# A change to a kernel

A Trainium2 kernel in raw Bass. Each change is traced through the code before it is run; then its result is given, and at the end why.

## The inputs

From the reference program:

~~~python
D_MODEL = 1024
BATCH = 1
SEQ = 256
DEPTH = 2
CHUNK = 64
Q_BLOCK = 128
EPS = 1e-6
NEG_INF = -1e30
GM_WIDTH = 512
GM_GROUPS = 4
GM_CH = GM_WIDTH // GM_GROUPS
GM_SPAN = 128
MLA_HEADS = 4
MLA_Q_RANK = 256
MLA_KV_RANK = 128
MLA_NOPE = 128
MLA_ROPE = 64
MLA_V = 128
ROPE_THETA = 10000.0
DIFF_HEADS = 4
DIFF_HEAD = 64
DIFF_V = 2 * DIFF_HEAD
REL_BUCKETS = 32
REL_MAX_DIST = 128
N_BRANCH = 3
BRANCH_WIDTH = 512
FFN_DENSE = 2816
N_EXPERTS = 8
TOP_K = 2
FFN_EXPERT = 3584
N_DENSE = (DEPTH + 1) // 2
N_MOE = DEPTH // 2
A_COLS = 2 * GM_WIDTH
C_Q_COLS = DIFF_HEADS * 2 * DIFF_HEAD
C_K_COLS = DIFF_HEADS * 2 * DIFF_HEAD
C_V_COLS = DIFF_HEADS * DIFF_V
IN_SIZES = (A_COLS, MLA_Q_RANK, MLA_KV_RANK, MLA_ROPE, C_Q_COLS, C_K_COLS, C_V_COLS)
IN_SPLITS = tuple(int(v) for v in np.cumsum(IN_SIZES)[:-1])
IN_WIDTH = int(sum(IN_SIZES))
kernel_name = 'hybrid_gmlp_mla_diffattn_moe_encoder'
~~~

The reference program's inputs, by name, type and shape:

~~~text
x: float32 [1, 256, 1024]
g_mix: float32 [2, 1024]
w_in: float32 [2, 1024, 3008]
gm_ln_g: float32 [2, 512]
gm_ln_b: float32 [2, 512]
gm_w_s: float32 [2, 4, 128, 128]
gm_b_s: float32 [2, 4, 128]
mla_g_cq: float32 [2, 256]
mla_g_ckv: float32 [2, 128]
mla_w_uq: float32 [2, 256, 768]
mla_w_ukv: float32 [2, 128, 1024]
diff_lq1: float32 [2, 64]
diff_lk1: float32 [2, 64]
diff_lq2: float32 [2, 64]
diff_lk2: float32 [2, 64]
diff_g_sub: float32 [2, 128]
rel_bias: float32 [32, 4]
w_gate: float32 [2, 3, 1024, 1024]
b_gate: float32 [2, 3, 1024]
w_branch: float32 [2, 3, 512, 1024]
w_o: float32 [2, 1024, 1024]
g_ffn: float32 [2, 1024]
ffn_w1: float32 [1, 1024, 2816]
ffn_w3: float32 [1, 1024, 2816]
ffn_w2: float32 [1, 2816, 1024]
moe_router: float32 [1, 1024, 8]
moe_w1: float32 [1, 8, 1024, 3584]
moe_w3: float32 [1, 8, 1024, 3584]
moe_w2: float32 [1, 8, 3584, 1024]
g_final: float32 [1024]
~~~

## The kernel

This version passes the check below. Parts that the changes do not touch are left out, as marked.

~~~python
import math
from contextlib import ExitStack
import concourse.bass as bass
from concourse import mybir
F32 = mybir.dt.float32
F32R = mybir.dt.float32r
I32 = mybir.dt.int32
ALU = mybir.AluOpType
ACT = mybir.ActivationFunctionType
AX = mybir.AxisListType
P = 128
TOKENS, D, DEPTH = 256, 1024, 2
NB = TOKENS // P
KD = D // P
# ... lines 15 to 17 left out
HEADS = 4
GM = 512
QR, KVR, NOPE, ROPE, VD = 256, 128, 128, 64, 128
HD = 64
QC = NOPE + ROPE
CW = QR + KVR + ROPE
FD, FE, NE = 2816, 3584, 8
MLA_SCALE = float(NOPE + ROPE) ** -0.5
DIFF_SCALE = float(HD) ** -0.5
BUCKETS, MAX_DIST = 32, 128
SCORE = P + TOKENS
SLOT = P
EXTRA = 2 * TOKENS // (SLOT + 1)
SLOTS = NE + EXTRA
# ... lines 32 to 40 left out
ORDER = [(p, m, q) for p, m in ((0, 0), (0, 1), (1, 0), (1, 1), (0, 2), (2, 0), (2, 1), (1, 2), (3, 0), (3, 1), (2, 2), (3, 2))
# ... lines 42 to 45 left out
    return max(n for n, (p2, m2, _) in enumerate(ORDER) if (p2, m2) == (p, m))
# ... lines 47 to 53 left out
EARLY = 2
# ... lines 55 to 63 left out
R_FFN = R_MIX + DEPTH * KD
# ... lines 65 to 69 left out
ROWS = R_BS + DEPTH * 4
G_ROUTE = R_FFN + KD
T_ID = 0
# ... lines 73 to 82 left out
MIX_UNITS = 34
G_DQ, G_DK, G_C, G_DV, G_V, G_U = range(6)
G_GATES = [6, 7, 8, 9, 10, 13]
G_BRS = [11, 12, 14, 15, 16, 17]
G_O = 18
MIX_GROUPS = 20
BR_READS = [(1, 1), (0, 1), (0, 2), (1, 2), (0, 3), (1, 3)]
RAW, HI = 4, 3
FSTEPS = -(-FD // 512)
FFN_UNITS = 6 * FSTEPS
LAYER0_UNITS = MIX_UNITS + FFN_UNITS
def group_units(g):
    if g >= G_O:
        return [MIX_UNITS - 4 + g - G_O, MIX_UNITS - 2 + g - G_O]
    first = sum(1 if i in G_BRS else 2 for i in range(g))
    return [first] if g in G_BRS else [first, first + 1]
def last_unit(g):
    return group_units(g)[-1]
MIX_USES = (
# ... lines 102 to 105 left out
    + [("BA0", 0), ("BA1", 1), ("AT0", 2), ("AT1", 3), ("AV0", 0), ("AT2", 2), ("AT3", 3)]
    + [("AV1", 1), ("PT0", 2), ("PT1", 3), ("PV0", 0), ("PT2", 2), ("PT3", 3)]
    + [("PV1", 1), ("DT0", 2), ("DT1", 3)]
)
USES = (
    [(("init", "TV"), 0)]
    + [((0, n), b) for n, b in MIX_USES]
    + [((1, n), b) for n, b in MIX_USES]
)
def nth_use(key):
    at = [k for k, _ in USES].index(key)
    bank = USES[at][1]
    return bank, sum(b == bank for _, b in USES[:at + 1])
def lambda_init(layer):
    return 0.8 - 0.6 * math.exp(-0.3 * layer)
def encoder(nc, ins, out):
    ctx = ExitStack()
    with ctx:
        arena_bytes = 212480
        base = -(-nc.sbuf_base // 512) * 512
        ctx.enter_context(nc.sbuf_tensor("arena", [P, arena_bytes // 4], F32))
        def at(name, offset, shape, dtype=F32):
            size = 4
            for n in shape[1:]:
                size *= n
            assert offset + size <= arena_bytes, name
            return nc.alloc_sbuf_tensor_at(name, shape, dtype, offset=base + offset)
        place = [0]
        def keep(name, shape, dtype=F32):
            size = 4
            for n in shape[1:]:
                size *= n
            t = at(name, place[0], shape, dtype)
            place[0] += -(-size // 32) * 32
            return t
        X = keep("X", [P, NB, D])
        over_xn = place[0]
        xn = keep("xn", [P, NB, D])
        over_h = place[0]
        hhi = keep("hhi", [P, KD, TOKENS], F32R)
        hlo = keep("hlo", [P, KD, TOKENS], F32R)
        hT = at("hT", over_h, [P, KD, TOKENS])
# ... lines 148 to 151 left out
        pcol = keep("pcol", [P, ROWS])
# ... lines 153 to 162 left out
        nrs = keep("nrs", [P, 5, NB])
        st = keep("st", [P, 18, 8])
        rt = keep("rt", [P, KD, NE])
        place[0] = -(-place[0] // 512) * 512
# ... lines 167 to 170 left out
        wlo = [w(f"wlo{i}", 8192 * i, [P, 4, 512], F32R) for i in range(RAW)]
        whi = [w(f"whi{i}", 8192 * (RAW + i), [P, 4, 512], F32R) for i in range(HI)]
# ... lines 173 to 182 left out
        tv = w("tv", o + 4096, [HEADS, 2 * TOKENS - 1])
# ... lines 184 to 190 left out
        rb = w("rb", o + 2560, [BUCKETS, HEADS])
# ... lines 192 to 194 left out
        onehot = w("onehot", o + 2048, [BUCKETS, 2 * TOKENS - 1])
# ... lines 196 to 241 left out
        hehi = w("hehi", o, [P, KD, SLOT], F32R)
        helo = w("helo", o + 4096, [P, KD, SLOT], F32R)
        Gm = w("Gm", o + 8192, [P, NB, SLOT])
# ... lines 245 to 250 left out
        xs = xn[:, 0, :]
        last_hi = at("last_hi", over_xn + 4096, [P, 4, SLOT], F32R)
        last_lo = at("last_lo", over_xn + 6144, [P, 4, SLOT], F32R)
        place[0] = work + o
        lgT = keep("lgT", [NE, TOKENS])
# ... lines 256 to 259 left out
        sel = keep("sel", [P, NB, NE])
# ... lines 261 to 275 left out
        metai = keep("metai", [P, EXTRA + 2], I32)
# ... lines 277 to 285 stand in the diff
        row0 = keep("row0", [P, NE])
# ... lines 287 to 294 left out
        big = [ctx.enter_context(nc.psum_tensor(f"big{i}", [P, 2, 512], F32)) for i in range(2)]
        small = ctx.enter_context(nc.psum_tensor("small", [P, 4, 512], F32))
        def sem(name):
            return ctx.enter_context(nc.semaphore(name))
        x_in = [sem(f"x_in{b}") for b in range(NB)]
        cols_in = sem("cols_in")
        tab_in = sem("tab_in")
        ident_in = sem("ident_in")
        cold_ready = sem("cold_ready")
        rel_in = sem("rel_in")
        lqk_in = sem("lqk_in")
        bias_row = sem("bias_row")
        bias_out = sem("bias_out")
        bias_in = sem("bias_in")
        mix_in = sem("mix_in")
        raw_in = [sem(f"raw_in{i}") for i in range(RAW)]
        hi_ready = sem("hi_ready")
        lo_ready = sem("lo_ready")
        unit_done = sem("unit_done")
        filled = [sem(f"filled{i}") for i in range(4)]
        freed = [sem(f"freed{i}") for i in range(4)]
# ... lines 316 to 319 left out
        x_ready = sem("x_ready")
        ss_ready = sem("ss_ready")
        var_ready = sem("var_ready")
        sd_ready = sem("sd_ready")
# ... lines 324 to 330 stand in the diff
        first_block = sem("first_block")
# ... lines 332 to 360 left out
        mlo_ready = sem("mlo_ready")
        fsil_ready = sem("fsil_ready")
        fh_ready = sem("fh_ready")
# ... lines 364 to 370 stand in the diff
        lgt_ready = sem("lgt_ready")
        logits_turned = sem("logits_turned")
        logits_done = sem("logits_done")
        counts_read = sem("counts_read")
        lmax_ready = sem("lmax_ready")
# ... lines 376 to 381 stand in the diff
        elo_ready = sem("elo_ready")
# ... lines 383 to 395 left out
        gather_done = sem("gather_done")
        he_ready = sem("he_ready")
# ... lines 398 to 402 left out
        hehi_ready = sem("hehi_ready")
# ... lines 404 to 416 left out
        w_in, w_gate, w_branch, w_o = ins["w_in"], ins["w_gate"], ins["w_branch"], ins["w_o"]
# ... lines 418 to 444 left out
        units = [(mixer_unit(0, u), 4, CW if u in (4, 5) else 512) for u in range(MIX_UNITS)]
# ... lines 446 to 452 left out
        NU = len(units)
# ... lines 454 to 469 left out
        def group_end(l, g):
            return l * LAYER0_UNITS + last_unit(g) + 1
# ... lines 472 to 475 left out
        def _(sp):
            for b in range(NB):
                sp.dma_start(X[:, b, :], ins["x"][0, b * P:(b + 1) * P, :]).then_inc(x_in[b], 16)
# ... lines 479 to 488 stand in the diff
            def expert_unit(e, n):
# ... lines 490 to 523 left out
        def _(pool):
            pool.dma_start(rb[:, :], ins["rel_bias"]).then_inc(rel_in, 16)
            pool.dma_start(onehot[:, :], ins["onehot"]).then_inc(rel_in, 16)
            def middle_weights(l):
                row = ins["gm_ln_g"][l:l + 1, :].to_broadcast([P, GM])
                pool.dma_start(lng[:, :], row).then_inc(mix_in, 16)
                row = ins["gm_ln_b"][l:l + 1, :].to_broadcast([P, GM])
                pool.dma_start(lnb[:, :], row).then_inc(mix_in, 16)
                pool.dma_start(wuq[:, :, :], ins["mla_w_uq"][l].rearrange("(k p) n -> p k n", p=P)).then_inc(mix_in, 16)
                pool.dma_start(wukv[:, :], ins["mla_w_ukv"][l]).then_inc(mix_in, 16)
                pool.dma_start(wsr[:, :, :], ins["gm_w_s"][l].rearrange("g p q -> p g q")).then_inc(mix_in, 16)
            pool.wait_ge(raw_in[1], 16)
            for i, name in enumerate(("diff_lq1", "diff_lk1", "diff_lq2", "diff_lk2")):
                src = ins[name].rearrange("(a l) d -> a (l d)", a=1).to_broadcast([P, DEPTH * HD])
                pool.dma_start(lqk[:, i, :], src).then_inc(lqk_in, 16)
            pool.dma_start(rt[:, :, :], ins["moe_router"][0].rearrange("(k p) e -> p k e", p=P)).then_inc(router_in, 16)
            middle_weights(0)
            pool.wait_ge(freed[0], 1)
            pool.dma_start(bias_line[:, :], tv[:, :]).then_inc(bias_row, 16)
            pool.wait_ge(bias_row, 16)
            line = bass.AP(bias_line, 0, [[0, P], [1, skew_row]])
            pool.dma_start(skew[:, :], line).then_inc(bias_out, 16)
            pool.wait_ge(bias_out, 16)
            width = 2 * TOKENS - 1
            for b, (c, keys) in enumerate(((0, P), (P, TOKENS))):
                src = bass.AP(skew, TOKENS - 1 - b * P, [[skew_row - 1, P], [width, HEADS], [1, keys]])
                pool.dma_start(bmask[:, :, c:c + keys], src).then_inc(bias_in, 16)
            pool.wait_ge(x_ready, 4)
# ... lines 552 to 580 stand in the diff
            pool.tensor_tensor(mark[:, :], eps[:, :], eps[:, :], ALU.add).then_inc(marked, 1)
            pool.wait_ge(routed, 1)
# ... lines 583 to 589 stand in the diff
                pool.wait_ge(y_ready, s)
                pool.tensor_tensor(mark[:, :], eps[:, :], eps[:, :], ALU.add).then_inc(marked, 1)
                pool.dma_start(y_all[bass.ds(SLOT * (s - 1), SLOT), :], ysb[:, :]).then_inc(y_out, 16)
            pool.wait_ge(marked, 2 * last + 1)
            pool.wait_ge(y_out, 16 * (last + 1))
            pool.tensor_tensor(mark[:, :], eps[:, :], eps[:, :], ALU.add).then_inc(marked, 1)
            for i in range(2 * NB):
# ... lines 597 to 604 left out
                pool.tensor_tensor(X[:, b, :], X[:, b, :], ysb[:, :], ALU.add).then_inc(early_added, 1)
        LQK_LOADS = 4
        MIX_LOADS = 5
        BLOCK_COLS = ((0, P), (P, TOKENS))
        def norm_place(n, k):
# ... lines 610 to 619 stand in the diff
        def _(act):
            split = [0]
            def split_to(n):
                while split[0] <= min(n, NU - 1):
                    u = split[0]
                    _, kt, cols = units[u]
                    act.wait_ge(raw_in[u % RAW], 16 * (u // RAW + 1))
                    if u >= HI:
                        act.wait_ge(unit_done, u - HI + 1)
                    act.activation(whi[u % HI][:, 0:kt, 0:cols], raw[u % RAW][:, 0:kt, 0:cols],
                                   ACT.Copy).then_inc(hi_ready, 1)
                    split[0] += 1
# ... lines 632 to 794 left out
            act.dma_start(pcol[:, :], ins["columns"]).then_inc(cols_in, 16)
# ... lines 796 to 799 left out
            def unit_hi(s, n):
                act.wait_ge(eraw_in[n % RING], 16 * (UNITS // RING * s + n // RING + 1))
                if not (isinstance(s, int) and s == 0 and n < EHI):
# ... lines 803 to 811 stand in the diff
                    act.activation(ysb[:, 0:512], small[0:SLOT, 0, :], ACT.Copy).then_inc(y_half, 1)
                act.wait_ge(eunit_done, UNITS * s + UNITS)
                if last_one:
                    act.activation(ysb[:, 512:1024], small[0:SLOT, 1, :], ACT.Copy).then_inc(y_half, 1)
                    return
                act.activation(ysb[:, :], flat2(small[0:SLOT, 0:2, :]), ACT.Copy).then_inc(y_ready, 1)
            def turned(s, t):
                act.wait_ge(hid_turned, HE * s + t + 1)
                hi, _ = turn_tiles(t)
                act.activation(hi.rearrange("p a n -> p (a n)"), small[:, turn_bank(t), :], ACT.Copy).then_inc(ahi_ready, 1)
            def slot(s, first=False):
                for n in range(UNITS):
                    if first and n == EHI - 1:
# ... lines 825 to 833 stand in the diff
                            i = act.activation(ex[:, b, :], lg[:, b, :], ACT.Exp, bias=lmax[:, b:b + 1],
                                               scale=nrs[:, 3, b:b + 1])
# ... lines 836 to 853 left out
                    if n == GATES_TURNED + 2 and first:
                        act.wait_ge(gt_done, 1)
                        act.activation(GT[:, :, :].rearrange("j b t -> j (b t)"), small[0:SLOT, 2, 0:NB * P],
                                       ACT.Copy).then_inc(gt_ready, 1)
# ... lines 858 to 887 stand in the diff
            with act.Fori(1, last + 1) as s:
# ... lines 889 to 896 left out
            for i in range(4):
                b, half = divmod(i, 2)
                act.wait_ge(spread_added, i + 1)
                part = slice(512 * half, 512 * half + 512)
# ... lines 901 to 910 left out
        def _(dve):
# ... lines 912 to 917 left out
            def split_to(n):
                while split[0] <= min(n, NU - 1):
                    u = split[0]
                    _, kt, cols = units[u]
                    dve.wait_ge(hi_ready, u + 1)
                    dve.tensor_tensor(wlo[u % RAW][:, 0:kt, 0:cols], raw[u % RAW][:, 0:kt, 0:cols],
                                      whi[u % HI][:, 0:kt, 0:cols].bitcast(F32), ALU.subtract).then_inc(lo_ready, 1)
                    split[0] += 1
# ... lines 926 to 955 left out
            def wait_filled(l, use):
                bank, n = nth_use((l, use))
                dve.wait_ge(filled[bank], n)
                return bank
# ... lines 960 to 985 left out
            def unit_lo(s, n):
                dve.wait_ge(ehi_ready, UNITS * s + n + 1)
                dve.tensor_tensor(elo[n % RING][:, :], eraw[n % RING][:, :],
                                  ehi[HI_OF[n]][:, :].bitcast(F32), ALU.subtract).then_inc(elo_ready, 1)
            def mixer(l):
                u0 = l * LAYER0_UNITS
                norm(2 * l, R_MIX + KD * l)
                if l == 0:
                    split_to(3)
                    bank = wait_filled("init", "TV")
                    dve.tensor_copy(tv[:, :], small[0:HEADS, bank, 0:2 * TOKENS - 1]).then_inc(freed[bank], 1)
                    for i in range(DEPTH):
                        dve.tensor_scalar(gsub[:, i:i + 1], pcol[:, R_SUB + i:R_SUB + i + 1], 1.0 - lambda_init(i), None, ALU.mult)
                    dve.tensor_scalar(bgh[:, :], pcol[:, R_BG:R_BG + DEPTH * 3 * KD], 0.5, None, ALU.mult).then_inc(pcol_ready, 1)
                    dve.wait_ge(lqk_in, 16 * LQK_LOADS)
                    for i in range(DEPTH):
                        for j in range(2):
                            part = slice(HD * i, HD * i + HD)
# ... lines 1004 to 1165 left out
                for i in range(2, 6):
                    split_to(u0 + last_unit(G_BRS[i]) + 2)
                    branch(i)
                    if i >= 4:
                        half = i - 4
                        part = slice(4 * half, 4 * half + 4)
                        dve.wait_ge(mhi_ready, 2 * l + half + 1)
                        dve.scalar_tensor_tensor(hlo[:, part, :], merged[:, part, :], 0.5, hhi[:, part, :].bitcast(F32),
                                                 ALU.mult, ALU.subtract).then_inc(mlo_ready, 1)
                split_to(u0 + MIX_UNITS)
                if l:
# ... lines 1177 to 1193 stand in the diff
                    b = ffn_base(f)
                    nt = ffn_width(f) // P
# ... lines 1196 to 1198 left out
                    dve.wait_ge(unit_done, b + 4)
# ... lines 1200 to 1207 left out
                for half in range(2):
                    for b in range(NB):
# ... lines 1210 to 1213 left out
                        part = X[:, b, 512 * half:512 * half + 512]
                        dve.tensor_tensor(part, part, small[:, 2 * b + half, :], ALU.add).then_inc(x_ready, 1)
# ... lines 1216 to 1220 left out
            own(dve.memset(mmask[0:CHUNK, SCORE - CHUNK:SCORE], MASKED))
# ... lines 1222 to 1233 stand in the diff
            mine = bc(lg[:, :, :], 3, [P, NB, NE, NE])
# ... lines 1235 to 1254 left out
            def gated():
# ... lines 1256 to 1259 left out
                own(dve.tensor_reduce(in_last[:, :, :], of_last[:, :, :, :], AX.X, ALU.add))
                for b in range(NB):
                    i = dve.tensor_scalar(Gg[:, b, :], iota, in_last[:, 0, b:b + 1], in_last[:, 1, b:b + 1],
# ... lines 1263 to 1271 stand in the diff
                own(dve.tensor_tensor(ex[:, :, :], ex[:, :, :], sel[:, :, :], ALU.mult))
                own(dve.tensor_reduce(lsum[:, :], ex[:, :, :], AX.X, ALU.add))
# ... lines 1274 to 1304 left out
            def destinations():
# ... lines 1306 to 1319 left out
                own(i)
# ... lines 1321 to 1334 stand in the diff
                dve.tensor_tensor(lo.rearrange("p a n -> p (a n)"), small[:, turn_bank(t), :],
                                  hi.rearrange("p a n -> p (a n)").bitcast(F32), ALU.subtract).then_inc(alo_ready, 1)
            def slot(s, first=False):
                for n in range(UNITS):
# ... lines 1339 to 1350 left out
                    for p in range(PAIRS):
                        if n == unit_end(p, 1) + 3:
                            dve.wait_ge(eunit_done, UNITS * s + unit_end(p, 1) + 1)
                            dve.wait_ge(sil_done, PAIRS * s + p + 1)
                            cols = slice(0, pair_width(p))
                            dve.tensor_tensor(hid[:, cols], hid[:, cols], flat2(big[1][0:SLOT, :, :])[:, cols],
# ... lines 1357 to 1364 stand in the diff
            slot(0, first=True)
            dve.wait_ge(routed, 1)
            last = dve.value_load(metai[0:1, EXTRA:EXTRA + 1], min_val=NE - 1, max_val=SLOTS - 1)
# ... lines 1368 to 1374 left out
            for i in range(4):
                b, half = divmod(i, 2)
                dve.wait_ge(spread_done, i + 1)
                part = X[:, b, 512 * half:512 * half + 512]
# ... lines 1379 to 1391 left out
        def _(pe):
            ident = tab[:, T_ID:T_ID + P]
            def mm3(o, sh, sl, mh, ml, start, stop, **kw):
                pe.matmul(o, sh, mh, start=start, stop=False, **kw)
                pe.matmul(o, sh, ml, start=False, stop=False, **kw)
                return pe.matmul(o, sl, mh, start=False, stop=stop, **kw)
            def token_unit(u, outs, ahi, alo, k0, first, last, tell=False):
                _, kt, cols = units[u]
                pe.wait_ge(lo_ready, u + 1)
                for b in range(NB):
                    for k in range(kt):
                        i = mm3(outs[b][:, 0:cols], ahi[:, k0 + k, b * P:b * P + P], alo[:, k0 + k, b * P:b * P + P],
                                whi[u % HI][:, k, 0:cols], wlo[u % RAW][:, k, 0:cols],
                                first and k == 0, last and k == kt - 1)
# ... lines 1406 to 1411 stand in the diff
                for n in range(cols // P):
                    for k in range(kt):
                        if lows is not None and n == 0:
                            pe.wait_ge(norm_lo, lows + k + 1)
                        i = mm3(big[pr][:, n // 2, 256 * (n % 2):256 * (n % 2) + 256],
                                whi[u % HI][:, k, n * P:n * P + P], wlo[u % RAW][:, k, n * P:n * P + P],
                                ahi[:, k0 + k, :], alo[:, k0 + k, :],
                                first and k == 0 and n % 2 == 0, last and k == kt - 1, skip_group_check=True)
                i.then_inc(unit_done, 1)
            def features(l, g, lows=None, after=None):
# ... lines 1422 to 1429 stand in the diff
                for j in range(2):
                    token_unit(l * LAYER0_UNITS + last_unit(g) - 1 + j, [big[g % 2][:, b, :] for b in range(NB)],
                               hhi, hlo, 4 * j, j == 0, j == 1)
            def branch(l, i):
                feature_unit(l * LAYER0_UNITS + last_unit(G_BRS[i]), G_BRS[i] % 2, bhi[i // 2], blo[i // 2], 0, True, True)
            def turn(o, src, n=P):
                return pe.transpose(o, src, ident[0:n, 0:n])
            def take(l, use):
                bank, n = nth_use((l, use))
                if n > 1:
                    pe.wait_ge(freed[bank], n - 1)
                return bank
            def wait_out(l, *uses):
                for use in uses:
                    bank, n = nth_use((l, use))
                    pe.wait_ge(freed[bank], n)
            def busy(count, o=small[:, 3, :]):
                for _ in range(count):
                    pe.matmul(o, ident, tab[:, 0:512], start=True, stop=True)
# ... lines 1449 to 1485 left out
            def diff_values(l, j):
# ... lines 1487 to 1494 left out
                m.then_inc(filled[bank], 1)
            def mla_values(l, j):
                bank = take(l, f"PV{j}")
                for hh in range(2):
                    h = 2 * j + hh
                    wait_out(l, f"PT{h}")
                    for b, kb, c in PIECES:
                        col = (2 * hh + b) * P
# ... lines 1503 to 1508 stand in the diff
                    bank = take("init", "TV")
# ... lines 1510 to 1515 stand in the diff
                if l == 0:
                    pe.wait_ge(tab_in, 16)
                features(l, G_DK)
                pe.wait_ge(qd_ready, l + 1)
                tokens(l, G_C)
# ... lines 1521 to 1626 left out
                branch(l, 4)
# ... lines 1628 to 1633 stand in the diff
                        pe.wait_ge(mlo_ready, 2 * l + j + 1)
                        token_unit(l * LAYER0_UNITS + group_units(g)[j], [big[g % 2][:, b, :] for b in range(NB)],
                                   hhi, hlo, 4 * j, j == 0, j == 1, tell=bool(j))
# ... lines 1637 to 1654 left out
            for _ in range(5):
                pe.matmul(small[:, 2, :], cold[:, 0:P], cold[:, :], start=True, stop=True)
            pe.wait_ge(ident_in, 16)
# ... lines 1658 to 1675 stand in the diff
            i.then_inc(logits_turned, 1)
            busy(2)
            pe.wait_ge(sel_ready, 1)
# ... lines 1679 to 1699 stand in the diff
                        pe.wait_ge(alo_ready, HE * s + (HE if p == PAIRS - 1 else 2 * p + 1 + q // 2))
                        if n == unit_end(0, 2) - 3 and not first:
                            pe.wait_ge(y_ready, s)
                        elif n == unit_end(0, 2) - 3:
                            pe.wait_ge(counts_read, 1)
                    pe.wait_ge(elo_ready, UNITS * s + n + 1)
                    hi, lo = unit_view(ehi[HI_OF[n]], n), unit_view(elo[n % RING], n)
                    if n == UNITS - 1:
                        ahi, alo = hidden_tiles(p)
                        for half in range(2):
                            cols = slice(512 * half, 512 * half + 512)
# ... lines 1711 to 1736 left out
                    for t in range(HE):
# ... lines 1738 to 1744 left out
                        for k in range(4):
                            c = 512 * (t % 2) + k * P
                            i = turn(small[:, turn_bank(t), SLOT * k:SLOT * k + SLOT], hid[:, c:c + P], SLOT)
                        i.then_inc(hid_turned, 1)
                    if n == GATHERED:
# ... lines 1750 to 1767 stand in the diff
                    pe.matmul(big[half][:, b, :], GT[:, b, :], ysb[:, 512 * half:512 * half + 512],
                              start=True, stop=True).then_inc(spread_done, 1)
def constants():
# ... lines 1771 to 1796 left out
    onehot = (np.arange(BUCKETS)[:, None] == bucket[None, :]).astype(np.float32)
    return t, onehot
# ... lines 1799 to 1805 stand in the diff
    import concourse.bacc as bacc
# ... lines 1807 to 1818 left out
~~~

## The check

Each version is built for the chip and then run in the instruction-level simulator with its race detector on. The run must end, and the outputs must be finite and agree with the reference within bounds. A version can fail by a data race, a semaphore race, a deadlock, NaN or inf, wrong values, a read of memory that it has not written, or a refusal by the build. The simulator fills memory that was never written with NaN and refuses most reads of bytes that still belong to an earlier tile.

## Change 1, to the kernel above

~~~diff
--- before.py
+++ after.py
@@ -277,9 +277,7 @@
         ones = keep("ones", [P, P])
         gfin = keep("gfin", [P, D])
         place[0] = -(-place[0] // 512) * 512
-        over_gain = place[0]
-        gffn = keep("gffn", [P, D])
-        ealo = at("ealo", over_gain, [P, 8, SLOT], F32R)
+        ealo = keep("ealo", [P, 8, SLOT], F32R)
         mark = keep("mark", [P, 1])
         counts = keep("counts", [P, NE])
         shift = keep("shift", [P, NE])
@@ -324,7 +322,6 @@
         rs_ready = sem("rs_ready")
         eps_ready = sem("eps_ready")
         xn_ready = [sem(f"xn_ready{b}") for b in range(NB)]
-        xg_ready = sem("xg_ready")
         norm_turned = sem("norm_turned")
         norm_hi = sem("norm_hi")
         norm_lo = sem("norm_lo")
@@ -364,7 +361,6 @@
         fhi_ready = sem("fhi_ready")
         flo_ready = sem("flo_ready")
         router_in = sem("router_in")
-        moe_in = sem("moe_in")
         fin_in = sem("fin_in")
         xt_act = sem("xt_act")
         xt_dve = sem("xt_dve")
@@ -376,6 +372,10 @@
         lexp_ready = sem("lexp_ready")
         sel_ready = sem("sel_ready")
         pos_done = sem("pos_done")
+        counted = sem("counted")
+        first_gather = sem("first_gather")
+        first_hehi = sem("first_hehi")
+        first_he = sem("first_he")
         routed = sem("routed")
         eraw_in = [sem(f"eraw_in{i}") for i in range(RING)]
         ehi_ready = sem("ehi_ready")
@@ -479,10 +479,10 @@
             for u in range(NU):
                 src, kt, cols = units[u]
                 if u == 1:
-                    sp.wait_ge(x_in[1], 16)
+                    sp.wait_ge(raw_in[0], 16)
                     sp.dma_start(tab[:, P:T_W], ins["table"][:, P:T_W]).then_inc(tab_in, 16)
                 if u == 2:
-                    sp.wait_ge(raw_in[0], 16)
+                    sp.wait_ge(raw_in[1], 16)
                 if u >= RAW:
                     sp.wait_ge(unit_done, u - RAW + 1)
                 sp.dma_start(raw[u % RAW][:, 0:kt, 0:cols], src).then_inc(raw_in[u % RAW], 16)
@@ -552,29 +552,25 @@
             pool.memset(zeros[:, :], 0.0).then_inc(zero_ready, 1)
             pool.wait_ge(zero_ready, 1)
             for s in range(SLOTS + 1):
+                pool.wait_ge(unit_done, MIX_UNITS + 6 + 3 * s // 2)
                 pool.dma_start(xs_all[SLOT * s:SLOT * s + SLOT, :], zeros[:, :]).then_inc(zeroed, 16)
             for s in range(NE - 1, SLOTS):
+                pool.wait_ge(unit_done, MIX_UNITS + 6 + 3 * (s + SLOTS + 2 - NE) // 2)
                 done = y_out if s == NE - 1 else zeroed
                 pool.dma_start(y_all[SLOT * s:SLOT * s + SLOT, :], zeros[:, :]).then_inc(done, 16)
             pool.wait_ge(x_ready, 8)
             middle_weights(1)
             pool.wait_ge(mlo_ready, 2 * DEPTH)
-            row = ins["g_ffn"][DEPTH - 1:DEPTH, :].to_broadcast([P, D])
-            pool.dma_start(gffn[:, :], row).then_inc(moe_in, 16)
-            pool.wait_ge(moe_in, 16)
+            row = ins["g_final"].rearrange("(a d) -> a d", a=1).to_broadcast([P, D])
+            pool.dma_start(gfin[:, :], row).then_inc(fin_in, 16)
             for b in range(NB):
                 pool.wait_ge(xn_ready[b], 7)
-                pool.tensor_tensor(xn[:, b, :], xn[:, b, :], gffn[:, :], ALU.mult).then_inc(xg_ready, 1)
-            row = ins["g_final"].rearrange("(a d) -> a d", a=1).to_broadcast([P, D])
-            pool.dma_start(gfin[:, :], row).then_inc(fin_in, 16)
-            pool.wait_ge(xg_ready, NB)
             pool.wait_ge(rows_ready, 1)
             for c in range(2):
                 for b in range(NB):
                     pool.indirect_dma_start(xs_all[:, :], bass.IndirectOffsetOnAxis(ap=rowi[:, c, b:b + 1], axis=0),
                                             xn[:, b, :], None).then_inc(scattered, 16)
             pool.wait_ge(scattered, 16 * 2 * NB)
-            pool.wait_ge(gather_done, 2)
             def slot_in(s):
                 pool.dma_start(xs, xs_all[bass.ds(SLOT * s, SLOT), :]).then_inc(xs_in, 16)
             slot_in(1)
@@ -583,7 +579,7 @@
             last = pool.value_load(metai[0:1, EXTRA:EXTRA + 1], min_val=NE - 1, max_val=SLOTS - 1)
             with pool.Fori(1, last + 1) as s:
                 pool.wait_ge(marked, 2 * s - 1)
-                pool.wait_ge(he_ready, 2 * s + 2)
+                pool.wait_ge(he_ready, 2 * s)
                 pool.tensor_tensor(mark[:, :], eps[:, :], eps[:, :], ALU.add).then_inc(marked, 1)
                 slot_in(s + 1)
                 pool.wait_ge(marked, 2 * s)
@@ -610,10 +606,13 @@
             q, j = k // 2, k % 2
             t = small[:, q, :] if n else big[q // 2][:, q % 2, :]
             return t[:, 256 * j:256 * j + 256]
-        def turned_place(k):
-            return small[:, k, 0:256] if k < 4 else big[k // 2 - 2][:, k % 2, 0:256]
-        def gather_place(s, i):
-            return small[:, 3 - i, :] if isinstance(s, int) and s == 0 else big[i][:, 1, :]
+        def turned_place(b, k):
+            return small[:, 2 * b + k // 4, P * (k % 4):P * (k % 4) + P]
+        def first_place(k):
+            t = (small[:, 3, :], small[:, 2, :], small[:, 1, :], big[1][:, 0, :])[k // 2]
+            return t[:, SLOT * (k % 2):SLOT * (k % 2) + SLOT]
+        def gather_place(i, k):
+            return big[i][:, 1, SLOT * k:SLOT * k + SLOT]
         def flat2(ap):
             return ap.rearrange("p a n -> p (a n)")
         @block.scalar
@@ -803,9 +802,11 @@
                     act.wait_ge(eunit_done, UNITS * s + hi_before(n))
                 act.activation(ehi[HI_OF[n]][:, :], eraw[n % RING][:, :], ACT.Copy).then_inc(ehi_ready, 1)
             def gathered(s, i):
-                act.wait_ge(gather_done, 2 * s + i + 1)
-                act.activation(flat2(hehi[:, 4 * i:4 * i + 4, :]), gather_place(s, i),
-                               ACT.Copy).then_inc(hehi_ready, 1)
+                act.wait_ge(gather_done, 2 * (s - 1) + i + 1)
+                for k in range(4):
+                    c = G_ROUTE + 4 * i + k
+                    a = act.activation(hehi[:, 4 * i + k, :], gather_place(i, k), ACT.Copy, scale=pcol[:, c:c + 1])
+                a.then_inc(hehi_ready, 1)
             def outputs(s, last_one=False):
                 if last_one:
                     act.wait_ge(y_first, s + 1)
@@ -825,9 +826,6 @@
                         act.wait_ge(logits_done, 1)
                     if first and n == EARLY:
                         act.wait_ge(unit_done, NU)
-                    if first and n == 9:
-                        for b in range(NB):
-                            act.activation(xn[:, b, :], X[:, b, :], ACT.Copy, scale=nrs[:, 3, b:b + 1]).then_inc(xn_ready[b], 1)
                     if first and n == 5:
                         act.wait_ge(lmax_ready, 1)
                         for b in range(NB):
@@ -858,30 +856,36 @@
                     if n in HE_TAKEN:
                         act.wait_ge(eunit_done, UNITS * s + unit_end(PAIRS - 1, 1) + 1)
                         gathered(s + 1, HE_TAKEN.index(n))
-            for n in range(EARLY):
-                act.wait_ge(unit_done, NU - 3 + n)
-                unit_hi(0, n)
+            act.wait_ge(unit_done, NU - 3)
+            unit_hi(0, 0)
             act.activation(warm[:, 3:4], eps[:, :], ACT.Sqrt)
-            def squares(half):
-                for b in range(NB):
-                    act.wait_ge(x_ready, 8 + 2 * half + b + 1)
+            def squares(b):
+                for half in range(2):
+                    act.wait_ge(x_ready, 8 + 2 * b + half + 1)
                     part = slice(512 * half, 512 * half + 512)
                     i = act.activation(xn[:, b, part], X[:, b, part], ACT.Square, accum_out=nss[:, 3, half, b:b + 1])
                 return i
+            def tokens_taken(b):
+                act.wait_ge(norm_turned, 12 + 2 * b + 1)
+                for k in range(4):
+                    act.activation(hT[:, k, P * b:P * b + P], turned_place(b, k), ACT.Copy,
+                                   scale=pcol[:, G_ROUTE + k:G_ROUTE + k + 1]).then_inc(xt_act, 1)
             squares(0)
-            for k in range(0, KD, 2):
-                act.wait_ge(norm_turned, 12 + k + 1)
-                act.activation(hT[:, k, :], turned_place(k), ACT.Copy,
-                               scale=pcol[:, G_ROUTE + k:G_ROUTE + k + 1]).then_inc(xt_act, 1)
+            tokens_taken(0)
+            tokens_taken(1)
             squares(1).then_inc(ss_ready, 1)
+            act.wait_ge(unit_done, NU - 2)
+            unit_hi(0, 1)
             act.wait_ge(var_ready, 4)
             act.activation(nsd[:, 3, :], nvar[:, 3, :], ACT.Sqrt, scale=1.0 / D, bias=eps[:, :]).then_inc(sd_ready, 1)
-            for i in range(2):
-                act.wait_ge(gather_done, i + 1)
-                for k in range(4 * i, 4 * i + 4):
-                    a = act.activation(hehi[:, k, :], gather_place(0, i)[:, SLOT * (k % 4):SLOT * (k % 4) + SLOT], ACT.Copy,
-                                       scale=pcol[:, G_ROUTE + k:G_ROUTE + k + 1])
-                a.then_inc(hehi_ready, 1)
+            act.wait_ge(rs_ready, 4)
+            for b in range(NB):
+                act.activation(xn[:, b, :], X[:, b, :], ACT.Copy, scale=nrs[:, 3, b:b + 1]).then_inc(xn_ready[b], 1)
+            for k in range(KD):
+                act.wait_ge(first_gather, k // 2 + 1)
+                a = act.activation(hehi[:, k, :], first_place(k), ACT.Copy, scale=pcol[:, G_ROUTE + k:G_ROUTE + k + 1])
+                if k % 2:
+                    a.then_inc(first_hehi, 1)
             slot(0, first=True)
             act.wait_ge(routed, 1)
             last = act.value_load(metai[0:1, EXTRA:EXTRA + 1], min_val=NE - 1, max_val=SLOTS - 1)
@@ -1177,17 +1181,30 @@
                     dve.memset(ones[:, :], 1.0)
                     dve.memset(qS[:, :, :], -1.0)
                     dve.memset(gS[:, :, :], 0.0)
-                if l:
-                    for n in range(EARLY):
-                        unit_lo(0, n)
-                for g in (G_O, G_O + 1):
-                    for b in range(NB):
-                        if b == 0:
-                            dve.wait_ge(first_block, 4 * l + g - G_O + 1)
-                        else:
-                            dve.wait_ge(unit_done, group_end(l, g))
-                        part = X[:, b, 512 * (g - G_O):512 * (g - G_O) + 512]
-                        dve.tensor_tensor(part, part, big[g % 2][:, b, :], ALU.add).then_inc(x_ready, 1)
+                def add(b, g):
+                    if b == 0:
+                        dve.wait_ge(first_block, 4 * l + g - G_O + 1)
+                    else:
+                        dve.wait_ge(unit_done, group_end(l, g))
+                    part = X[:, b, 512 * (g - G_O):512 * (g - G_O) + 512]
+                    dve.tensor_tensor(part, part, big[g % 2][:, b, :], ALU.add).then_inc(x_ready, 1)
+                def tokens_taken(b):
+                    dve.wait_ge(norm_turned, 12 + 2 * b + 2)
+                    for k in range(4, KD):
+                        dve.tensor_scalar(hT[:, k, P * b:P * b + P], turned_place(b, k), pcol[:, G_ROUTE + k:G_ROUTE + k + 1],
+                                          None, ALU.mult).then_inc(xt_dve, 1)
+                if l == 0:
+                    for g in (G_O, G_O + 1):
+                        for b in range(NB):
+                            add(b, g)
+                else:
+                    unit_lo(0, 0)
+                    add(0, G_O)
+                    add(0, G_O + 1)
+                    add(1, G_O)
+                    tokens_taken(0)
+                    add(1, G_O + 1)
+                    tokens_taken(1)
             def dense():
                 norm(1, R_FFN)
                 for f in range(FSTEPS):
@@ -1222,12 +1239,8 @@
             mixer(0)
             dense()
             mixer(1)
-            for k in range(1, KD, 2):
-                dve.wait_ge(norm_turned, 12 + k + 1)
-                dve.tensor_scalar(hT[:, k, :], turned_place(k), pcol[:, G_ROUTE + k:G_ROUTE + k + 1], None,
-                                  ALU.mult).then_inc(xt_dve, 1)
             dve.wait_ge(logits_done, 1)
-            dve.tensor_copy(lgT[:, :], small[0:NE, 0, 0:TOKENS]).then_inc(lgt_ready, 1)
+            dve.tensor_copy(lgT[:, :], big[0][0:NE, 0, 0:TOKENS]).then_inc(lgt_ready, 1)
             dve.wait_ge(logits_turned, 1)
             own(dve.tensor_copy(lg[:, :, :], small[:, 1, 0:NB * NE].rearrange("p (b e) -> p b e", b=NB)))
             low = bc(tab[:, T_LOW:T_LOW + NE * NE].rearrange("p (e f) -> p e f", e=NE), 1, [P, NB, NE, NE])
@@ -1263,9 +1276,12 @@
                                           ALU.is_equal, ALU.mult)
                 i.then_inc(gg_ready, 1)
             def gathered(s, i):
-                dve.wait_ge(hehi_ready, 2 * s + i + 1)
-                dve.tensor_tensor(flat2(helo[:, 4 * i:4 * i + 4, :]), gather_place(s, i),
-                                  flat2(hehi[:, 4 * i:4 * i + 4, :]).bitcast(F32), ALU.subtract).then_inc(he_ready, 1)
+                dve.wait_ge(hehi_ready, 2 * (s - 1) + i + 1)
+                for k in range(4):
+                    c = G_ROUTE + 4 * i + k
+                    d = dve.scalar_tensor_tensor(helo[:, 4 * i + k, :], gather_place(i, k), pcol[:, c:c + 1],
+                                                 hehi[:, 4 * i + k, :].bitcast(F32), ALU.mult, ALU.subtract)
+                d.then_inc(he_ready, 1)
             def gate_values():
                 dve.wait_ge(lexp_ready, 1)
                 dve.wait_ge(sel_ready, 1)
@@ -1321,14 +1337,15 @@
                 own(dve.tensor_reduce(chosen[:, :, :], mine_t[:, :, :, :], AX.X, ALU.add))
                 dve.tensor_copy(rowi[:, :, :], chosen[:, 0:2, :]).then_inc(rows_ready, 1)
             picked()
-            dve.tensor_copy(counts[:, :], small[:, 1, NB * NE:(NB + 1) * NE]).then_inc(counts_read, 1)
-            for i in range(2):
-                dve.wait_ge(hehi_ready, i + 1)
-                for k in range(4 * i, 4 * i + 4):
-                    d = dve.scalar_tensor_tensor(helo[:, k, :], gather_place(0, i)[:, SLOT * (k % 4):SLOT * (k % 4) + SLOT],
-                                                 pcol[:, G_ROUTE + k:G_ROUTE + k + 1], hehi[:, k, :].bitcast(F32),
-                                                 ALU.mult, ALU.subtract)
-                d.then_inc(he_ready, 1)
+            dve.wait_ge(counted, 1)
+            dve.tensor_copy(counts[:, :], small[:, 0, 0:NE]).then_inc(counts_read, 1)
+            unit_lo(0, 1)
+            for k in range(KD):
+                dve.wait_ge(first_hehi, k // 2 + 1)
+                d = dve.scalar_tensor_tensor(helo[:, k, :], first_place(k), pcol[:, G_ROUTE + k:G_ROUTE + k + 1],
+                                             hehi[:, k, :].bitcast(F32), ALU.mult, ALU.subtract)
+                if k % 2:
+                    d.then_inc(first_he, 1)
             def turned(s, t):
                 dve.wait_ge(ahi_ready, HE * s + t + 1)
                 hi, lo = turn_tiles(t)
@@ -1357,8 +1374,6 @@
                                               ALU.mult).then_inc(act_done, 1)
                     for t in range(HE):
                         if n == TAKEN[t]:
-                            if first and t == 0:
-                                dve.wait_ge(xg_ready, NB)
                             turned(s, t)
                     if n in HE_TAKEN:
                         gathered(s + 1, HE_TAKEN.index(n))
@@ -1406,6 +1421,18 @@
                     if tell and b == 0:
                         i.then_inc(first_block, 1)
                 i.then_inc(unit_done, 1)
+            def token_pair(us, outs, ahi, alo, k0, between):
+                for b in range(NB):
+                    for half, u in enumerate(us):
+                        _, kt, cols = units[u]
+                        if b == 0:
+                            pe.wait_ge(lo_ready, u + 1)
+                        elif half:
+                            between()
+                        for k in range(kt):
+                            i = mm3(outs[half][b][:, 0:cols], ahi[:, k0 + k, b * P:b * P + P], alo[:, k0 + k, b * P:b * P + P],
+                                    whi[u % HI][:, k, 0:cols], wlo[u % RAW][:, k, 0:cols], False, k == kt - 1)
+                        i.then_inc((first_block, unit_done)[b], 1)
             def feature_unit(u, pr, ahi, alo, k0, first, last, lows=None):
                 _, kt, cols = units[u]
                 pe.wait_ge(lo_ready, u + 1)
@@ -1422,8 +1449,6 @@
                 for j in range(2):
                     if j and after is not None:
                         after()
-                    if lows is not None and l == 0 and j == 0:
-                        pe.wait_ge(norm_lo, 4)
                     feature_unit(l * LAYER0_UNITS + last_unit(g) - 1 + j, g % 2, hhi, hlo, 4 * j, j == 0, j == 1,
                                  None if lows is None else lows + 4 * j)
             def tokens(l, g):
@@ -1503,6 +1528,18 @@
                         m = pe.matmul(small[:, bank, col:col + P], vM[:, kb, h * P:h * P + P],
                                       pt[h][:, c * P:c * P + P], start=kb == 0, stop=kb == b)
                 m.then_inc(filled[bank], 1)
+            def tokens_turned(b):
+                pe.wait_ge(x_ready, 8 + 2 * b + 2)
+                for k in range(KD):
+                    i = turn(turned_place(b, k), X[:, b, k * P:k * P + P])
+                    if k % 4 == 3:
+                        i.then_inc(norm_turned, 1)
+            def logits(b):
+                for k in range(KD):
+                    pe.wait_ge((xt_act, xt_dve)[k // 4], 4 * b + k % 4 + 1)
+                    i = pe.matmul(big[0][0:NE, 0, P * b:P * b + P], rt[:, k, :], hT[:, k, P * b:P * b + P], start=k == 0,
+                                  stop=k == KD - 1)
+                return i
             def mixer(l):
                 norm(2 * l)
                 if l == 0:
@@ -1510,6 +1547,8 @@
                     pe.wait_ge(rel_in, 32)
                     pe.matmul(small[0:HEADS, bank, 0:2 * TOKENS - 1], rb[:, :], onehot[:, :], start=True,
                               stop=True).then_inc(filled[bank], 1)
+                    for _ in range(4):
+                        pe.matmul(small[:, 3, 0:P], ident, ident, start=True, stop=True)
                 features(l, G_DQ, 2 * KD * l)
                 if l == 0:
                     pe.wait_ge(norm_lo, KD)
@@ -1628,6 +1667,12 @@
                 pe.wait_ge(br_read[1], 3 * l + 2)
                 branch(l, 5)
                 for j in range(2):
+                    if j and l:
+                        pe.wait_ge(mlo_ready, 2 * l + 2)
+                        token_pair([LAYER0_UNITS + group_units(g)[1] for g in (G_O, G_O + 1)],
+                                   [[big[half][:, b, :] for b in range(NB)] for half in range(2)], hhi, hlo, 4,
+                                   lambda: tokens_turned(0))
+                        continue
                     for g in (G_O, G_O + 1):
                         if not j:
                             pe.wait_ge(br_read[g % 2], 3 * l + 3)
@@ -1658,18 +1703,10 @@
             mixer(0)
             dense()
             mixer(1)
-            wait_out(1, *(f"{n}{j}" for n in ("PV", "DT") for j in range(2)))
-            busy(1)
-            pe.wait_ge(x_ready, 12)
-            for k in range(KD):
-                for b in range(NB):
-                    i = turn(turned_place(k)[:, P * b:P * b + P], X[:, b, k * P:k * P + P])
-                i.then_inc(norm_turned, 1)
             pe.wait_ge(router_in, 16)
-            for k in range(KD):
-                pe.wait_ge((xt_act, xt_dve)[k % 2], k // 2 + 1)
-                i = pe.matmul(small[0:NE, 0, 0:TOKENS], rt[:, k, :], hT[:, k, :], start=k == 0, stop=k == KD - 1)
-            i.then_inc(logits_done, 1)
+            logits(0)
+            tokens_turned(1)
+            logits(1).then_inc(logits_done, 1)
             pe.wait_ge(lgt_ready, 1)
             for b in range(NB):
                 i = turn(small[:, 1, NE * b:NE * b + NE], lgT[:, b * P:b * P + P], NE)
@@ -1679,21 +1716,17 @@
             tri = tab[:, T_TRI:T_TRI + P]
             pe.matmul(small[:, 1, 0:NE], tri, sel[:, 0, :], start=True, stop=True)
             pe.matmul(small[:, 1, NE:2 * NE], ones[:, :], sel[:, 0, :], start=True, stop=False)
-            pe.matmul(small[:, 1, NE:2 * NE], tri, sel[:, 1, :], start=False, stop=True)
-            pe.matmul(small[:, 1, 2 * NE:3 * NE], ones[:, :], sel[:, 0, :], start=True, stop=False)
-            pe.matmul(small[:, 1, 2 * NE:3 * NE], ones[:, :], sel[:, 1, :], start=False, stop=True).then_inc(pos_done, 1)
-            def gather(i):
-                for k in range(4):
-                    for b in range(NB):
-                        m = pe.matmul(gather_place(0, i)[:, SLOT * k:SLOT * k + SLOT], X[:, b, (4 * i + k) * P:(4 * i + k + 1) * P],
-                                      Gm[:, b, :], start=b == 0, stop=b == NB - 1)
-                m.then_inc(gather_done, 1)
+            pe.matmul(small[:, 1, NE:2 * NE], tri, sel[:, 1, :], start=False, stop=True).then_inc(pos_done, 1)
+            pe.matmul(small[:, 0, 0:NE], ones[:, :], sel[:, 0, :], start=True, stop=False)
+            pe.matmul(small[:, 0, 0:NE], ones[:, :], sel[:, 1, :], start=False, stop=True).then_inc(counted, 1)
             def slot(s, first=False):
                 for n in range(UNITS):
                     p, m, q = ORDER[n]
                     tiles = unit_view(ehi[HI_OF[n]], n).shape[1]
-                    if n in (0, 2):
-                        pe.wait_ge(he_ready, 2 * s + 1 + n // 2)
+                    if first and n < 4:
+                        pe.wait_ge(first_he, n + 1)
+                    elif not first and n in (0, 2):
+                        pe.wait_ge(he_ready, 2 * (s - 1) + 1 + n // 2)
                     if m < 2 and q == 0 and p:
                         pe.wait_ge((sil_done, act_done)[m], PAIRS * s + p)
                     if m == 2:
@@ -1750,18 +1783,20 @@
                         pe.wait_ge(xs_in, 16 * (s + 1))
                         for j in range(2):
                             for k in range(4):
-                                i = turn(big[j][:, 1, SLOT * k:SLOT * k + SLOT], xs[:, (4 * j + k) * P:(4 * j + k + 1) * P])
+                                i = turn(gather_place(j, k), xs[:, (4 * j + k) * P:(4 * j + k + 1) * P])
                             i.then_inc(gather_done, 1)
-            busy(1)
             pe.wait_ge(g_ready, 1)
-            for i in range(2):
-                gather(i)
+            for k in range(KD):
+                for b in range(NB):
+                    i = pe.matmul(first_place(k), X[:, b, k * P:k * P + P], Gm[:, b, :], start=b == 0, stop=b == NB - 1)
+                if k % 2:
+                    i.then_inc(first_gather, 1)
             slot(0, first=True)
             pe.wait_ge(routed, 1)
             last = pe.value_load(metai[0:1, EXTRA:EXTRA + 1], min_val=NE - 1, max_val=SLOTS - 1)
             with pe.Fori(1, last + 1) as s:
                 slot(s)
-            pe.wait_ge(he_ready, 2 * last + 4)
+            pe.wait_ge(he_ready, 2 * last + 2)
             for b in range(NB):
                 for half in range(2):
                     pe.wait_ge(y_half, half + 1)
@@ -1799,7 +1834,7 @@
 COLUMNS = ("g_mix", "g_ffn", "b_gate", "mla_g_cq", "mla_g_ckv", "diff_g_sub", "gm_b_s")
 NAMES = ("x", "w_in", "gm_ln_g", "gm_ln_b", "gm_w_s", "mla_w_uq",
          "mla_w_ukv", "diff_lq1", "diff_lk1", "diff_lq2", "diff_lk2", "rel_bias", "w_gate",
-         "w_branch", "w_o", "g_ffn", "ffn_w1", "ffn_w3", "ffn_w2", "moe_router", "moe_w1", "moe_w3", "moe_w2",
+         "w_branch", "w_o", "ffn_w1", "ffn_w3", "ffn_w2", "moe_router", "moe_w1", "moe_w3", "moe_w2",
          "g_final")
 def kernel(**inputs):
     import numpy as np
~~~

### Trace

1. Hunks in order.
- SBUF: `gffn` goes; `ealo` takes its place (8*128*4 = 4096 bytes, the size `gffn` had).
- Semaphores: `xg_ready` and `moe_in` go; `counted`, `first_gather`, `first_hehi`, `first_he` come.
- SP: start-up waits become `raw_in[0]`, `raw_in[1]`.
- Pool: zeroing DMAs paced by `unit_done`; gain multiply gone; `gfin` loaded earlier; `gather_done` wait gone; `he_ready` threshold 2s.
- Places: `turned_place(b, k)`, `first_place(k)`, `gather_place(i, k)`.
- ACT: gain applied in `gathered`; `xn` copy moved before slot 0; `squares` and `tokens_taken` per token block.
- DVE: adds reordered, `tokens_taken`, lgT from `big[0]`, counts from `small[:, 0]`, per-pair first gather.
- PE: `token_pair`, `norm_lo` 4 wait removed, `tokens_turned`, `logits`, four filler matmuls, first gather in four banks.
- `g_ffn` leaves NAMES.

2. Space and `ealo`. 4096 bytes replace 4096 at the same offset, so later `keep` offsets stay. The old wait `dve.wait_ge(xg_ready, NB)` only protected `gffn` under `ealo`; no `gffn` reader remains, so it is not needed.

3. SP and zeroing. `raw_in[0]` reaches 16 from unit 0's DMA, already issued when u == 1; `raw_in[1]` likewise at u == 2. The zeroing thresholds: SLOTS = 8+3 = 11, so the first loop peaks at s=11 with 34+6+16 = 56, and the second at s=10 with 40+3*15//2 = 62. Layer 0 has 34+36 = 70 units, and no printed layer 0 PE wait needs these DMAs. No cycle.

4. `gfin` early. It lands in a region laid over mixer scratch from `place[0] = work + o`. Could a mixer reader remain? The Pool waits `mlo_ready` 4, the last DVE read of `merged`, after the branches. `gffn` was loaded beside it at the same point. After it `X`, `hhi`, `hlo` and weights are live, outside that region. Closed.

5. Output pair of layer 1. `group_units` gives G_O = [30,32], G_O+1 = [31,33]. `token_pair` does unit 32 b=0, unit 33 b=0 (`first_block` 5, 6), unit 32 b=1 (`unit_done`), `tokens_turned(0)`, unit 33 b=1 (`unit_done`). `start` is False throughout, right because j=0 opened the groups. DVE: `x_ready` goes to 9, 10 after two b=0 adds, on `first_block` 4*1+1 and +2; `add(1, G_O)` waits for unit 32, which precedes `tokens_turned(0)`. PE waits `x_ready` 10, available. `add(1, G_O+1)` comes after `tokens_taken(0)`, which needs `norm_turned` 14, issued before unit 33's second half. No cycle.

6. `hT` shares bytes with `hhi` (`over_h`). Unit 33 b=1 still reads `hhi[:, 4..7, 128:256]` when `tokens_taken(0)` may write. That writes `hT[:, k, 0:128]`, disjoint columns; the b=0 matmuls precede the transposes, and the Trainium skill says (TensorE page) matmuls complete in program order. `tokens_taken(1)` writes 128:256 only after `norm_turned` 15, past unit 33. Closed.

7. PSUM of the turned tokens. Block 0 takes `small` banks 0 and 1, block 1 banks 2 and 3; ACT reads the even one after 12+2b+1, DVE the odd one after 12+2b+2. The signal comes at k%4==3, so each bank is complete before it is read. `wait_out(1, PV/DT)` vanished, but those results feed the branches, `merged`, `mlo_ready` and then `x_ready` 10. `logits(b)` writes `big[0]` bank 0, whose b=0 add is covered by `x_ready` 10; `add(1, G_O)` reads the other bank. `xt_act`/`xt_dve` reach 4 and 8, matching 4*b+k%4+1.

8. First gather. Banks: small 3, 2, 1, big[1] bank 0, with two tiles each and one increment per bank; ACT and DVE follow on `first_gather`, `first_hehi`. `busy(2)` writes small 3 on the PE itself, after `logits(1)` saw block 1 taken. Counts move to small 0, and DVE waits `counted`. Small 1 is rewritten for k=4 after `g_ready`; whether DVE has finished with positions in small 1 by then lies in left-out lines. Gm needs those positions, so at least that read precedes `g_ready`.
At n=0..3 PE waits `first_he` n+1, two tiles per unit; big[1] is rewritten from n=4, after `first_he` 4.

9. Renumbered slots. `gather_done` and `he_ready` now start with slot 1: ACT waits 2(s-1)+i+1; PE at slot s waits 2(s-1)+1 and +2; Pool at s waits 2s; the tail waits 2(last+1). All agree. Gain: rows scattered are X*rs, and `gathered` multiplies by `pcol[:, G_ROUTE+4i+k]`, with the transposed feature on partitions, in both hi and lo. Values agree.

10. `xn`. ACT waits `rs_ready` 4 and writes both blocks, `xn_ready` to 7. The increments of `rs_ready` are left out; `var_ready` 4 in the same place fits one per norm. Pool scatters after `xn_ready` and `rows_ready`, waits for 64, and only then loads `xs` over block 0. The removed `gather_done` wait guarded reads of X and Gm, not xn. DVE needs nothing of slot 0's ACT work before `g_ready` in the printed lines.

11. Removed `norm_lo` 4. Norm 0 sits in `big`: k=0,1 in `big[0]` bank 0, k=2,3 in bank 1. G_DQ writes `big[0]`. With only `norm_lo` >= 1, n=0, k=0 writes columns 0:256 of bank 0; might k=1 still be read at 256:512? Bytes are disjoint, and n=1 comes after `norm_lo` 4, but the PSUM page names same-bank access by two engines a collision. First, though, `feature_unit` waits `lo_ready` 1. In the printed DVE mixer `norm(...)` stands before `split_to(3)`; if norm does not split inside, `lo_ready` 1 already implies all eight lows. The body of DVE's norm is left out, so this remains open. The four filler matmuls write small 3, unread then, from `ident`, already waited for.

12. `unit_hi(0, 1)` moves after `squares(1)` and `unit_lo(0, 1)` after the counts; PE needs unit 1 only at n=1. Both waits are satisfiable, and later thresholds keep the same order.

13. Weighing. The riskiest new overlap, `hT` over `hhi`, closes by disjoint token columns. Semaphore counts agree throughout. Open points are the same-bank access in step 11, small 1 in step 8 and `rs_ready` in step 10, none certain from the printed lines; the first would be a bank conflict. A pass is forecast.

Verdict before the run: it passes the check (chance of passing: 66 in 100).

### Result

The version failed with a data race.

~~~text
PsumBankConflict: PSUM bank conflict (core 0): PE WRITE(big0) and the earlier DVE READ(big0) both use PSUM bank 0, partitions 0-31, and nothing orders them: the earlier instruction is DVE instruction #19 and engine PE is only synchronized with DVE instructions through #18.
Prior Instruction I-2532 : DVE TensorScalarPtr out=[dt.float32r@hlo_52_set+256:[[2048, 128], [1, 256]]] in=[dt.float32@big0_set+256:[[1024, 128], [1, 256]], dt.float32@pcol_57_set+1:[[96, 128], [1, 1]], dt.float32@hhi_51_set+256:[[2048, 128], [1, 256]]] op0=AluOpType.mult reverse0=False op1=AluOpType.subtract reverse1=False apply_transpose=False is_tensor_scalar_addr=False is_scalar_tensor_tensor=True is_tensor_tensor_scan=False negate_second_output=False  update:S[norm_lo]++1
Current Instruction I-3803 :  PE Matmult wait:S[norm_lo]>=1 out=[dt.float32@big0_set:[[1024, 128], [1, 256]]] in=[dt.float32r@hhi_51_set:[[2048, 128], [1, 256]], dt.float32r@whi0_79_set:[[2048, 128], [1, 128]]] start_tensor_calc=True stop_tensor_calc=False tile_size=(128, 128) tile_position=(0, 0) 
~~~

## Trying a fix

Step 11 found this place. Its `lo_ready` cover fails: the PE `Matmult` in `big0` bank 0 waits only `norm_lo` >= 1, while DVE #19 reads k=1 at +256 there. The PE has to wait for 2, bank 0's last low.

~~~diff
--- before.py
+++ after.py
@@ -1450,4 +1450,6 @@
                     if j and after is not None:
                         after()
+                    if lows is not None and l == 0 and j == 0:
+                        pe.wait_ge(norm_lo, 2)
                     feature_unit(l * LAYER0_UNITS + last_unit(g) - 1 + j, g % 2, hhi, hlo, 4 * j, j == 0, j == 1,
                                  None if lows is None else lows + 4 * j)
~~~

`norm_lo` 2 comes after DVE's reads of k=0 and k=1, and ACT's reads likely precede them through `norm_hi`. Bank 1 is first written at n=2, after the wait for 4 at n=0, k=3. No cycle arises, since the lows need no unit matmul. The remaining risk is a hidden second fault: the rewrite of `small` bank 1 in the first gather, whose readers are partly in left-out lines, or the changed counts of step 9. Chance of passing: 77 in 100.

The patched version passed the check.

The run confirms that the wait for 2 orders the PE write behind DVE's reads of both tiles in that bank, and it showed no second fault; the patched version was not run on a chip. The patch cures the fault. It gives up the start of G_DQ before tile 1's low part, and keeps the change's freedom from the lows of tiles 2 and 3 there. No further place needs mending: G_DK, which writes `big[1]`, still waits for `norm_lo` at `KD`.

## Why change 1 failed

The rule that decides is that two engines may not use one PSUM bank and quadrant unordered, even at disjoint columns; the message applies it, and the Trainium skill's PSUM page has it. Before the change, `pe.wait_ge(norm_lo, 4)` kept PE out until all four tiles of norm 0 in `big[0]` were read. A chip would be harmed when the two accesses overlap in time: that page measured `PSUM_COLLISION` and mostly wrong reads.

The trace in hindsight. Step 11 found the right pair, bank and column halves, and cited the bank rule. It then left the point open because "`lo_ready` 1 already implies all eight lows" if DVE's norm splits no unit, and step 13 forecast a pass.

The printed code spoke against that idea. `feature_unit` executes `pe.wait_ge(lo_ready, u + 1)` before any `pe.wait_ge(norm_lo, lows + k + 1)`. If the first wait covered all eight lows, the per-tile waits in layer 0 and the removed wait for 4 would all be idle. The 4 also matches the four tiles that norm 0 keeps in `big[0]`, which marks it as the bank guard. The run bears this out: PE had passed `lo_ready` and was still not ordered after tile 1's low. DVE's norm therefore likely splits unit 0 inside its left-out body.

The recounted numbers hold: 56, 62 and 70 in step 3, and the slot counts in step 9. The other open points, small 1 in step 8 and `rs_ready` in step 10, were left untouched by the patch, and the patched version passed with them.

To carry over. When a change removes a whole-group wait before a PSUM write and leaves only per-tile waits, check which tiles share the written bank: the PSUM page forbids another engine's simultaneous access to that bank and quadrant, read or write, even at other columns.
